# A change to a kernel

A Trainium2 kernel in raw Bass. Each change is traced through the code before it is run; then its result is given, and at the end why.

## The inputs

From the reference program:

~~~python
D_MODEL = 1024
BATCH = 1
SEQ = 1024
DEPTH = 2
GDN_HEADS = 4
GDN_HEAD_DIM = 128
GDN_WIDTH = GDN_HEADS * GDN_HEAD_DIM
GDN_CHUNK = 64
SHORT_CONV = 4
SSD_HEADS = 8
SSD_HEAD_DIM = 64
SSD_WIDTH = SSD_HEADS * SSD_HEAD_DIM
SSD_GROUPS = 2
SSD_STATE = 128
SSD_CHUNK = 64
SSD_XBC = SSD_WIDTH + 2 * SSD_GROUPS * SSD_STATE
HY_SPLITS = (GDN_WIDTH, GDN_WIDTH, GDN_WIDTH, GDN_WIDTH, GDN_HEADS, GDN_HEADS, SSD_WIDTH, SSD_XBC, SSD_HEADS)
HY_IN = sum(HY_SPLITS)
HY_OUT = GDN_WIDTH + SSD_WIDTH
NSA_HEADS = 16
NSA_KV_GROUPS = 2
NSA_HEAD_DIM = 64
NSA_KV = NSA_KV_GROUPS * NSA_HEAD_DIM
CMP_BLOCK = 32
CMP_STRIDE = 16
CMP_HIDDEN = 256
SEL_BLOCK = 64
SEL_TOPK = 6
WINDOW = 512
Q_BLOCK = 64
NSA_SPLITS = (NSA_HEADS * NSA_HEAD_DIM,) + (NSA_KV,) * 6 + (3 * NSA_HEADS,)
NSA_IN = sum(NSA_SPLITS)
NSA_OUT = NSA_HEADS * NSA_HEAD_DIM
D_FF = 256 * ((8 * D_MODEL // 3 + 255) // 256)
FFN_CONV = 3
EPS = 1e-6
SEL_FORCE = 1e9
kernel_name = 'hybrid_gdn_ssd_nsa_convffn'
~~~

The reference program's inputs, by name, type and shape:

~~~text
x: float32 [1, 1024, 1024]
norm_mix: float32 [2, 1024]
norm_ffn: float32 [2, 1024]
norm_final: float32 [1024]
hy_w_in: float32 [1, 1024, 3600]
gdn_conv: float32 [1, 4, 1536]
gdn_a_log: float32 [1, 4]
gdn_dt_bias: float32 [1, 4]
gdn_norm: float32 [1, 128]
ssd_conv: float32 [1, 4, 1024]
ssd_conv_bias: float32 [1, 1024]
ssd_a_log: float32 [1, 8]
ssd_dt_bias: float32 [1, 8]
ssd_d: float32 [1, 8]
ssd_norm: float32 [1, 512]
hy_w_out: float32 [1, 1024, 1024]
nsa_w_in: float32 [1, 1024, 1840]
cmp_pos_k: float32 [1, 32, 64]
cmp_w1_k: float32 [1, 2048, 256]
cmp_w2_k: float32 [1, 256, 64]
cmp_pos_v: float32 [1, 32, 64]
cmp_w1_v: float32 [1, 2048, 256]
cmp_w2_v: float32 [1, 256, 64]
nsa_w_out: float32 [1, 1024, 1024]
ffn_w_up: float32 [2, 1024, 5632]
ffn_conv: float32 [2, 3, 5632]
ffn_conv_bias: float32 [2, 5632]
ffn_w_down: float32 [2, 2816, 1024]
~~~

## The kernel

This version passes the check below. Parts that the changes do not touch are left out, as marked.

~~~python
import concourse.bass as bass
from concourse import mybir
from contextlib import ExitStack
UPTO = 99
def hybrid_nsa_program(nc, x, norm_mix, norm_ffn, norm_final, hy_w_in, gdn_conv, gdn_a_log, gdn_dt_bias,
                       gdn_norm, ssd_conv, ssd_conv_bias, ssd_a_log, ssd_dt_bias, ssd_d, ssd_norm, hy_w_out,
                       nsa_w_in, cmp_pos_k, cmp_w1_k, cmp_w2_k, cmp_pos_v, cmp_w1_v, cmp_w2_v, nsa_w_out,
                       ffn_w_up, ffn_conv, ffn_conv_bias, ffn_w_down, out):
    f32, f32r, i32 = mybir.dt.float32, mybir.dt.float32r, mybir.dt.int32
    ALU, ACT, AX = mybir.AluOpType, mybir.ActivationFunctionType, mybir.AxisListType
    P = 128
    SEQ, DM = x.shape[1], x.shape[2]
    MT = DM // P
    TT = SEQ // P
# ... lines 15 to 19 left out
    FT = DFF // P
    GROUPS = [(0, 8), (8, 7), (15, 7)]
    H16, DH, JH, NG = 16, 64, 8, 2
    NC = (SEQ - 32) // 16 + 1
    NB = SEQ // 64
    BIG = 1e30
    C_MIX, C_FFN, C_FIN, C_GCONV, C_SCONV, C_SBIAS = 0, 2 * MT, 4 * MT, 5 * MT, 5 * MT + 48, 5 * MT + 80
    C_FCONV = 128
    C_FBIAS = C_FCONV + 6 * 2 * FT
# ... lines 29 to 35 left out
    with ctx:
        def sb(name, shape, dt=f32):
            return ctx.enter_context(nc.sbuf_tensor(name, shape, dt))
        def sem(name):
            return ctx.enter_context(nc.semaphore(name))
        with nc.sbuf_tensor("YH", [P, MT, SEQ], f32r) as YH, nc.sbuf_tensor("YL", [P, MT, SEQ], f32r) as YL:
            pass
        Z = sb("Z", [P, 2 * MT, SEQ])
# ... lines 44 to 47 left out
        WL = sb("WL", [P, 2, MT, P], f32r)
        with nc.sbuf_tensor("MH", [P, 8, SEQ], f32r) as MH, nc.sbuf_tensor("ML", [P, 8, SEQ], f32r) as ML:
            pass
        X = sb("X", [P, 19, SEQ])
        XF = X[:, :, :].rearrange("p m n -> p (m n)")
        PTF = sb("PTF", [P, C_POS + 32])
        IDENT, ONES = sb("IDENT", [P, P]), sb("ONES", [P, P])
        UT = sb("UT", [P, P])
        GWH, GWL = sb("GWH", [P, MT, 48], f32r), sb("GWL", [P, MT, 48], f32r)
        ALOG, DTB, DSK = sb("ALOG", [P, NH]), sb("DTB", [P, NH]), sb("DSK", [P, 4])
        EPSC = sb("EPSC", [P, 2])
        SM = sb("SM", [P, 12, 96])
        SMF = SM[:, :, :].rearrange("p k n -> p (k n)")
        GATE = SMF[:, 384:768].rearrange("p (c n) -> p c n", c=TT)
        BB = SMF[:, 0:2 * TT * NB].rearrange("p (i b) -> p i b", b=NB)
# ... lines 63 to 69 stand in the diff
        W1 = [ZF[:, i * 4096:(i + 1) * 4096].rearrange("p (l n) -> p l n", l=16) for i in range(2)]
        KV2 = [Z[:, 8 + 2 * i:10 + 2 * i, :] for i in range(2)]
        BLK = [ZF[:, (12 + 2 * i) * SEQ:(12 + 2 * i) * SEQ + 16 * NG * NC].rearrange("p (l g n) -> p l g n", l=16, g=NG)
               for i in range(2)]
        H1 = X[:, 9, 0:4 * NG * NC].rearrange("p (f n) -> p f n", f=4)
        KCM = X[:, 9, 512:512 + NG * NC].rearrange("p (g n) -> p g n", g=NG)
        VCM = X[0:NC, 9, 640:768].rearrange("p (g n) -> p g n", g=NG)
        CS = [X[:, 10, i * 512:i * 512 + JH * NC].rearrange("p (h n) -> p h n", h=JH) for i in range(2)]
        CB = [X[:, 12, i * 512:i * 512 + JH * NC].rearrange("p (h n) -> p h n", h=JH) for i in range(2)]
        PTC = [X[0:NC, 8, :], X[0:NC, 18, :]]
        IMPP = ZF[:, 0:16 * 65].rearrange("p (i n) -> p i n", i=16)
        NDC = Z[:, 2, 0:TT * NC].rearrange("p (c n) -> p c n", c=TT)
        VI, MUL, ADD = [Z[:, 3, i * 128:(i + 1) * 128].rearrange("p (c b) -> p c b", c=TT) for i in range(3)]
        IMP = Z[:, 3, 512:768].rearrange("p (i b) -> p i b", i=16)
# ... lines 84 to 107 stand in the diff
        GWR = SMF[:, 0:MT * 48].rearrange("p (k n) -> p k n", k=MT)
        XI = SMF[:, 9 * 96:9 * 96 + 2 * P].rearrange("p (a n) -> p a n", a=2).bitcast(i32)
        PS = ctx.enter_context(nc.psum_tensor("PS", [P, 8, HALF], f32))
        PSF = PS[:, :, :].rearrange("p b n -> p (b n)")
        def ps_pair(a):
            return PSF[:, (4 + 2 * a) * HALF:(6 + 2 * a) * HALF]
        def X2(ap, k):
            return ap[:, k * SEQ:(k + 1) * SEQ]
        def out_tile(k):
            return 8 + k
        def gemm_ps(slot):
            return PSF[:, slot * 1024:slot * 1024 + 1024]
        xt_scratch = nc.dram_tensor("xt_scratch", [P, MT * SEQ], f32).ap()
        w_loaded = [sem("w_loaded0"), sem("w_loaded1")]
        (w_split, gemm_done, psum_free, x_loaded, par_loaded, vec_loaded, gw_loaded, gw_split, consts, par_t, pt_ready,
         xt_ready, xt_used, sq_ready, sq_used, ss_ready, rt_ready, yf_ready, yh_ready, y_ready,
         spilled, restored, xt_used_odd, w_hi, cn_mul, act_chain, dve_chain, pool_chain) = [sem(n) for n in (
# ... lines 125 to 127 left out
        (tap_ready, conv_act, cn_sq, cn_ss, cn_rt, gp_ready, sm_a, sm_v, gam_ready, lv_ready, ij_ready) = [sem(n) for n in (
            "tap_ready conv_act cn_sq cn_ss cn_rt gp_ready sm_a sm_v gam_ready lv_ready ij_ready").split()]
        (bc_ready, bc_eg, bc_dif, kk_ready, qk_ready, kt_ready, vt_ready, dif_ready, dec_ready, eg_ready, dmask,
         tmask, a_ready, qkm_ready, kdone, vb_ready, qd_ready, bm_ready, m_ready, mt0_ready, t1_ready, t1_sb, xt_done,
         mt_ready, wk_ready, nwk_ready, u_ready, u_sb, o_ready, o_sb, m2_ready, mt2_ready, s_ready) = [sem("gdn_" + n) for n in (
             "bc_ready bc_eg bc_dif kk_ready qk_ready kt_ready vt_ready dif_ready dec_ready eg_ready dmask "
             "tmask a_ready qkm_ready kdone vb_ready qd_ready bm_ready m_ready mt0_ready t1_ready t1_sb xt_done "
             "mt_ready wk_ready nwk_ready u_ready u_sb o_ready o_sb m2_ready mt2_ready s_ready").split()]
        (on_sq, on_ss, on_rt, za_act) = [sem("za_" + n) for n in "sq ss rt act".split()]
        (sbc_ready, sbc_eg, sbc_dif, cb_ready, btok_ready, xtok_ready, sdt_raw, sdt_exp, seg_ready, sdt_mask, ce_ready,
         w_ready, xd_ready, xe_ready, btok_sb, y_done, yb_ready, st_ready, hd_ready, hs_ready, zb_act, gn_sq,
         gn_ss, gn_rt, gn_done, os_hi) = [sem("ssd_" + n) for n in (
             "bc_ready bc_eg bc_dif cb_ready btok_ready xtok_ready dt_raw dt_exp eg_ready dt_mask ce_ready "
             "w_ready xd_ready xe_ready btok_sb y_done yb_ready st_ready hd_ready hs_ready zb_act gn_sq "
             "gn_ss gn_rt gn_done os_hi").split()]
        (f_tap, f_tap2, f_silu, f_mid, f_hi, f_lo, h_chain) = [sem("ffn_" + n) for n in "tap tap2 silu mid hi lo h_chain".split()]
        (n_half, v_t, v_sb, k2_loaded, w1_loaded, w2_loaded, blk_ready, h1_ready, h1_sb, kv_ready, kv_sb, slopes_ready,
         ndc_ready, cb_bias, cs_ready, c_sub, c_exp, c_p, c_t, c_pt, co_ready, co_sb, imp_c, gate_e, gate_ready,
         bb_ready) = [sem("nsa_" + n) for n in (
             "half v_t v_sb k2_loaded w1_loaded w2_loaded blk_ready h1_ready h1_sb kv_ready kv_sb slopes_ready "
# ... lines 148 to 156 stand in the diff
        T0_, T1_, T2_, T3_ = (small(k) for k in range(7, 11))
        BEG = small(11, GH)
        GP = X[:, 17, 0:TT * 16].rearrange("p (c n) -> p c n", c=TT)
        def chunk(c):
            return slice(c * P, (c + 1) * P)
# ... lines 162 to 188 left out
        HF = H[:, :, :].rearrange("p m n -> p (m n)")
# ... lines 190 to 209 left out
        par_pieces = []
        for row, src in stage_rows:
            at = 0
            while at < src.shape[0]:
                s_, r_ = divmod(row + at, P)
# ... lines 215 to 231 stand in the diff
        block = ctx.enter_context(nc.Block())
        @block.sync
        def _(sp):
            for tt in range(TT):
                sp.dma_start(Z[:, tt, :], x[0, chunk(tt), :]).then_inc(x_loaded, 16)
# ... lines 237 to 239 left out
            def load(n, slot, src):
                if not isinstance(n, int) or n >= 2:
                    sp.wait_ge(w_split, n - 1)
                sp.dma_start(WR[:, slot, 0:src.shape[1], :], src).then_inc(w_loaded[slot], 16)
# ... lines 244 to 277 left out
            if UPTO >= 4:
# ... lines 279 to 284 left out
                for dst, src in ((KS2, 10), (KW2, 12)):
                    for g, part in enumerate((lower, upper)):
                        for half in (lower, upper):
                            sp.dma_start(X[half, dst[g], :], X[part, src, :]).then_inc(k2_loaded, 16)
                sp.wait_ge(gp_ready, 2)
                for i in range(2):
                    for g, part in enumerate((lower, upper)):
                        sp.dma_start(KV2[i][lower, g, :], X[part, 8 + i, :]).then_inc(k2_loaded, 16)
                        sp.dma_start(KV2[i][upper, g, 0:SEQ - 1], X[part, 8 + i, 1:SEQ]).then_inc(k2_loaded, 16)
# ... lines 294 to 302 left out
            if UPTO == 99:
                for tt in range(TT):
                    sp.wait_ge(fout_sb, tt + 1)
                    sp.dma_start(out[0, chunk(tt), :], X[:, tt, :]).then_inc(out_stored, 16)
                sp.wait_ge(out_stored, 16 * TT)
# ... lines 308 to 312 left out
        def _(pool):
            n_chain = [0]
            def link(ins):
                n_chain[0] += 1
                ins.then_inc(pool_chain, 1)
                pool.wait_ge(pool_chain, n_chain[0])
            link(pool.memset(IDENT[:, :], 0.0))
            pool.affine_select(out=IDENT[:, :], in_=IDENT[:, :], compare_op=ALU.not_equal, fill=1.0, base=0,
                               pattern=[[-1, P]], channel_multiplier=1).then_inc(consts, 1)
            link(pool.memset(ONES[:, :], 1.0))
            pool.affine_select(out=UT[:, :], in_=ONES[:, :], compare_op=ALU.is_ge, fill=0.0, base=0,
                               pattern=[[1, P]], channel_multiplier=-1).then_inc(consts, 1)
            pool.iota(XI[:, 0, :], pattern=[[1, P]], base=0, channel_multiplier=0).then_inc(ij_ready, 1)
            pool.iota(XI[:, 1, :], pattern=[[0, P]], base=0, channel_multiplier=1).then_inc(ij_ready, 1)
            def split(n, slot, k, loads):
                pool.wait_ge(w_loaded[slot], loads)
                if not isinstance(n, int) or n >= 2:
                    pool.wait_ge(gemm_done, n - 1)
                pool.tensor_tensor(WH[:, slot, 0:k, :], WR[:, slot, 0:k, :], ONES[:, :].unsqueeze(1).broadcast_to([P, k, P]),
                                   ALU.mult).then_inc(w_hi, 1)
                pool.wait_ge(w_hi, n + 1)
                pool.tensor_tensor(WL[:, slot, 0:k, :], WR[:, slot, 0:k, :], WH[:, slot, 0:k, :].bitcast(f32),
                                   ALU.subtract).then_inc(w_split, 1)
# ... lines 336 to 358 left out
            def prep(c):
# ... lines 360 to 369 left out
                pool.tensor_tensor(heads4(QD_[p]), qv[:, :, chunk(c)], heads4(EG_[p]), ALU.mult).then_inc(qd_ready, 1)
# ... lines 371 to 432 left out
            y_lower(2, 3 * MT)
            splits(U_NSA + 2, 12)
            splits(U_NOUT, 2)
            for h in range(H16):
                g, j = divmod(h, JH)
# ... lines 438 to 443 stand in the diff
            link(pool.affine_select(out=NDC, in_=NDC, compare_op=ALU.is_ge, fill=-BIG, base=-31,
                                    pattern=[[P, TT], [-16, NC]], channel_multiplier=1))
            pool.iota(VI[0:64], pattern=[[-2, TT], [1, NB]], base=0, channel_multiplier=0,
                      allow_small_or_imprecise_dtypes=True).then_inc(ndc_ready, 1)
            pool.wait_ge(ndc_ready, 1)
            pool.iota(VI[64:P], pattern=[[-2, TT], [1, NB]], base=-1, channel_multiplier=0,
# ... lines 450 to 452 left out
            pool.affine_select(out=TRI, in_=TRI, compare_op=ALU.is_gt, fill=0.0, base=0,
                               pattern=[[1, NB], [-1, NB]], channel_multiplier=0).then_inc(ndc_ready, 1)
            link(pool.memset(IMPP, 0.0))
            pool.wait_ge(k2_loaded, 16 * 16)
            pool.wait_ge(slopes_ready, 1)
            for it in range(NG * TT):
                g, qt = divmod(it, TT)
                if it >= 2:
                    pool.wait_ge(cs_ready, it - 1)
                pool.tensor_tensor(CB[it % 2], NDC[:, qt, :].unsqueeze(1).broadcast_to([P, JH, NC]),
                                   SLOPE[:, g * JH:(g + 1) * JH].unsqueeze(2).broadcast_to([P, JH, NC]), ALU.mult).then_inc(cb_bias, 1)
            pool.wait_ge(bb_ready, 2)
            link(pool.iota(NDB, pattern=[[1, SEQ]], base=-(SEQ - P), channel_multiplier=-1, allow_small_or_imprecise_dtypes=True))
            link(pool.affine_select(out=NDB, in_=NDB, compare_op=ALU.is_ge, fill=-BIG, base=SEQ - P,
                                    pattern=[[-1, SEQ]], channel_multiplier=1))
# ... lines 468 to 490 stand in the diff
            ffn_splits(1, 3, 4 * MT)
        @block.scalar
        def _(act):
            n_chain = [0]
            def link(ins):
                n_chain[0] += 1
                ins.then_inc(act_chain, 1)
                act.wait_ge(act_chain, n_chain[0])
            def norm(r, n0=None):
# ... lines 500 to 508 left out
                act.activation(X[:, 16, :], PSF[:, 4 * HALF:6 * HALF], ACT.Sqrt, scale=1.0 / DM, bias=EPSC[:, 0:1]).then_inc(rt_ready, 1)
            def norm_upper(r):
                for m in range(MT):
                    act.wait_ge(yf_ready, r * MT + m + 1)
                    act.activation(YH[:, m, :], X[:, 17 + m % 2, :], ACT.Copy).then_inc(yh_ready, 1)
            for dst, src in par_pieces:
                act.dma_start(dst, src).then_inc(par_loaded, 16)
            for dst, src, lo in ((ALOG, gdn_a_log, 0), (ALOG, ssd_a_log, GH), (DTB, gdn_dt_bias, 0), (DTB, ssd_dt_bias, GH)):
                n = src.shape[1]
                act.dma_start(dst[:, lo:lo + n], src[0].partition_broadcast(P)).then_inc(vec_loaded, 16)
            for half in range(2):
                act.dma_start(DSK[half * 64:half * 64 + 64, :], ssd_d[0, half::2].partition_broadcast(64), allow_slow_non_contiguous=True).then_inc(vec_loaded, 16)
            for m in range(0, MT, 2):
                act.wait_ge(xt_ready, m + 1)
                act.activation(H[:, m, :], gemm_ps(0), ACT.Copy).then_inc(xt_used, 1)
            norm(0)
            norm_upper(0)
            def conv_tap(n, tile, wcol, bcol):
                act.wait_ge(gemm_done, n + 1)
                bias = 0.0 if bcol is None else PTF[:, bcol:bcol + 1]
                act.activation(X[:, tile, :], gemm_ps(n % 2), ACT.Identity, scale=PTF[:, wcol:wcol + 1], bias=bias).then_inc(tap_ready, 1)
                act.wait_ge(psum_free, n + 1)
                act.activation(X[:, tile, :], X[:, tile, :], ACT.Silu).then_inc(conv_act, 1)
            for n in range(12):
# ... lines 533 to 540 left out
                if 3 <= n <= 10:
# ... lines 542 to 546 left out
                    act.activation(X2(HF, 4 + t % 2), ps_pair(t % 2), ACT.Sqrt, scale=s, bias=EPSC[:, 1:2] if t < 4 else EPSC[:, 0:1]).then_inc(cn_rt, 1)
            act.wait_ge(sm_v, 1)
            link(act.activation(T0_, T0_, ACT.Abs))
            act.activation(T0_, T0_, ACT.Exp, scale=-1.0).then_inc(sm_a, 1)
            act.activation(BETA[:, :, 0:GH], BETA[:, :, 0:GH], ACT.Exp, scale=-1.0).then_inc(sm_a, 1)
            act.wait_ge(vec_loaded, 96)
            act.activation(ALOG[:, :], ALOG[:, :], ACT.Exp).then_inc(sm_a, 1)
# ... lines 554 to 556 left out
            act.activation(EGT, GAM, ACT.Exp).then_inc(sm_a, 1)
            act.activation(EL, T0_, ACT.Exp).then_inc(sm_a, 1)
            act.activation(EGL, T1_, ACT.Exp).then_inc(sm_a, 1)
            def prep(c):
                p = c % 2
                act.wait_ge(dif_ready, 2 * c + 1)
                act.activation(A_[p], A_[p], ACT.Exp, scale=-1.0).then_inc(dec_ready, 1)
                act.wait_ge(dif_ready, 2 * c + 2)
                act.activation(DT_[p], DT_[p], ACT.Exp).then_inc(dec_ready, 1)
                if c >= 2:
                    act.wait_ge(u_ready, c - 1)
                act.activation(EG_[p], PS[:, 4 + 3 * p, :], ACT.Exp).then_inc(eg_ready, 1)
# ... lines 569 to 593 left out
            for h in range(GH):
# ... lines 595 to 604 left out
                act.activation(X[:, 16, :], gemm_ps(n % 2), ACT.Silu).then_inc(za_act, 1)
                act.wait_ge(on_ss, h + 1)
                act.activation(X[:, 17, :], ps_pair(h % 2), ACT.Sqrt, scale=1.0 / P, bias=EPSC[:, 0:1]).then_inc(on_rt, 1)
# ... lines 608 to 611 left out
            for c in range(TT):
                act.wait_ge(sdt_raw, c + 1)
                act.activation(W8_[c % 2], W8_[c % 2], ACT.Exp).then_inc(sdt_exp, 1)
                if c >= 2:
                    act.wait_ge(y_done, c - 1)
                act.activation(EG8_[c % 2], PSF[:, 0:1024], ACT.Exp).then_inc(seg_ready, 1)
                act.wait_ge(btok_ready, c + 1)
                act.activation(BT_[c % 2][:, 0:256], PS[:, 6, 0:256], ACT.Copy).then_inc(btok_sb, 1)
            for m in range(4):
# ... lines 621 to 624 left out
                act.activation(X[:, 16 + m % 2, :], gemm_ps(n % 2), ACT.Silu).then_inc(zb_act, 1)
# ... lines 626 to 629 left out
                if m % 2 == 1:
                    g = m // 2
                    act.wait_ge(gn_ss, m + 1)
                    act.activation(X[:, 2 + g, :], ps_pair(g), ACT.Sqrt, scale=1.0 / 256, bias=EPSC[:, 0:1]).then_inc(gn_rt, 1)
            for k in range(MT):
                if k >= 4:
                    act.wait_ge(gn_done, k - 3)
                act.activation(YH[:, k, :], X[:, out_tile(k), :], ACT.Copy).then_inc(os_hi, 1)
            def ffn(l, norm_no):
# ... lines 639 to 641 left out
                for first, count in GROUPS:
                    with act.Fori(0, count) as j:
                        act.wait_ge(f_lo, j + (pairs + 1))
                        for s in range(2):
                            act.wait_ge(gemm_done, j * 2 + (n0 + s + 1))
                            tap = C_FCONV + l * 6 * FT + 2 * 2 * FT + s * FT + first
                            act.activation(X[:, 16 + s, :], gemm_ps(s), ACT.Identity, scale=PTF[:, bass.ds(j + tap, 1)],
                                           bias=PTF[:, bass.ds(j + (C_FBIAS + l * 2 * FT + s * FT + first), 1)]).then_inc(f_tap, 1)
# ... lines 650 to 652 left out
                        act.activation(MHF[:, bass.ds(j * SEQ, SEQ)], X[:, 16, :], ACT.Copy).then_inc(f_hi, 1)
# ... lines 654 to 662 left out
            for u in range(14):
                n = U_NSA + u
                act.wait_ge(gemm_done, n + 1)
                act.activation(X[:, u, 0:HALF], gemm_ps(n % 2)[:, 0:HALF], ACT.Copy, scale=DH ** -0.5 if u < MT else 1.0).then_inc(n_half, 1)
            act.wait_ge(gp_ready, 2)
            act.activation(GATE, PS[:, 4, 0:TT * 48].rearrange("p (c n) -> p c n", c=TT), ACT.Exp, scale=-1.0).then_inc(gate_e, 1)
            for i, t in enumerate((VS, VW)):
                act.wait_ge(v_t, i + 1)
                act.activation(X[:, t, :], gemm_ps(i), ACT.Copy).then_inc(v_sb, 1)
            for i in range(4):
                act.wait_ge(h1_ready, i + 1)
                act.wait_ge(k2_loaded, 16 * 16)
                act.activation(H1[:, i, :], PS[:, i, 0:NG * NC], ACT.Silu).then_inc(h1_sb, 1)
            for it in range(NG * TT + 1):
                if it < NG * TT:
                    act.wait_ge(c_sub, it + 1)
                    act.activation(CS[it % 2], CS[it % 2], ACT.Exp).then_inc(c_exp, 1)
                if it >= 1:
                    j = it - 1
                    act.wait_ge(c_t, j + 1)
# ... lines 683 to 701 stand in the diff
            if UPTO < 5:
                return
            ffn(1, 3)
            if UPTO < 99:
                return
            norm(4, U_FFN[1] + 60)
            for tt in range(TT):
                act.wait_ge(ft_ready, tt + 1)
                act.activation(X[:, tt, :], gemm_ps(tt % 2), ACT.Copy).then_inc(fout_sb, 1)
        @block.vector
        def _(dve):
            n_chain = [0]
            def link(ins):
                n_chain[0] += 1
                ins.then_inc(dve_chain, 1)
                dve.wait_ge(dve_chain, n_chain[0])
            def norm_sums(r, m):
# ... lines 719 to 721 left out
                if m == 1:
                    dve.tensor_tensor(X[:, 18, :], X[:, 16, :], X[:, 17, :], ALU.add).then_inc(sq_used, 2)
# ... lines 724 to 742 left out
            for m in range(1, MT, 2):
                dve.wait_ge(xt_ready, m + 1)
                dve.tensor_copy(H[:, m, :], gemm_ps(1)).then_inc(xt_used_odd, 1)
# ... lines 746 to 937 left out
            def ffn(l, norm_no, y0, last):
# ... lines 939 to 942 left out
                for first, count in GROUPS:
# ... lines 944 to 961 left out
                    if first + count < FT:
                        with dve.Fori(0, MT // 2) as m:
                            for s in range(2):
                                dve.wait_ge(gemm_done, m * 2 + (n0 + s + 1))
                                part = HF[:, bass.ds(m * 2 * SEQ + s * SEQ, SEQ)]
# ... lines 967 to 984 left out
            dve.reciprocal(GATE, GATE).then_inc(gate_ready, 1)
            dve.wait_ge(k2_loaded, 16 * 16)
            for i in range(2):
                for g in range(NG):
                    src = bass.AP(KV2[i].tensor, KV2[i].offset + g * SEQ, [list(KV2[i].ap[0]), [2, 16], [16, NC]])
                    dve.tensor_tensor(BLK[i][:, :, g, :], src, PTF[:, C_POS + 16 * i:C_POS + 16 * i + 16].unsqueeze(2).broadcast_to([P, 16, NC]),
                                      ALU.add).then_inc(blk_ready, 1)
            dve.wait_ge(kv_ready, 1)
            dve.tensor_copy(KCM, PS[:, 4, 0:NG * NC].rearrange("p (g n) -> p g n", g=NG)).then_inc(kv_sb, 1)
            dve.tensor_copy(VCM, PS[0:NC, 5, 0:P].rearrange("p (g n) -> p g n", g=NG)).then_inc(kv_sb, 1)
# ... lines 995 to 1001 left out
            def cmp_front(it):
                g, qt = divmod(it, TT)
                cs = CS[it % 2]
                dve.wait_ge(sc_c, it + 1)
# ... lines 1006 to 1009 left out
                dve.tensor_tensor(cs.rearrange("p (e h) n -> p e h n", e=2),
                                  PS[:, banks, 0:4 * NC].rearrange("p e (h n) -> p e h n", h=4),
                                  CB[it % 2].rearrange("p (e h) n -> p e h n", e=2), ALU.add).then_inc(cs_ready, 1)
# ... lines 1013 to 1015 left out
                dve.tensor_tensor(cs, cs, CST[:, 0, :].unsqueeze(2).broadcast_to([P, JH, NC]), ALU.subtract).then_inc(c_sub, 1)
            def cmp_back(it):
# ... lines 1018 to 1022 left out
                dve.tensor_tensor(cs, cs, CST[:, 1, :].unsqueeze(2).broadcast_to([P, JH, NC]), ALU.mult).then_inc(c_p, 1)
                dve.wait_ge(c_p, it + 1)
                dve.tensor_reduce(out=IMPP[:, it, 1:1 + NC], in_=cs.rearrange("p h n -> p n h"), op=ALU.add, axis=AX.X).then_inc(imp_c, 1)
            def cmp_out(it):
                g, qt = divmod(it, TT)
                dve.wait_ge(co_ready, it + 1)
                dst = OACC[:, 4 * g:4 * g + 4, chunk(qt)].rearrange("p m (h d) -> p m h d", h=2)
                gate = GATE[:, qt, g * JH:(g + 1) * JH].rearrange("p (m h) -> p m h", h=2).unsqueeze(3).broadcast_to([P, 4, 2, DH])
                dve.tensor_tensor(dst, PS[:, 6 + it % 2, :].rearrange("p (m h d) -> p m h d", m=4, h=2), gate, ALU.mult).then_inc(co_sb, 1)
# ... lines 1032 to 1044 left out
            dve.wait_ge(imp_c, NG * TT)
            link(dve.tensor_tensor(IMP, cols(1), cols(2), ALU.add))
            link(dve.tensor_tensor(IMP, IMP, cols(3), ALU.add))
            link(dve.scalar_tensor_tensor(out=IMP, in0=IMP, scalar=2.0, in1=cols(0), op0=ALU.mult, op1=ALU.add))
            link(dve.tensor_tensor(IMP, IMP, cols(4), ALU.add))
            for g in range(NG):
                v = IMP[:, g * TT:(g + 1) * TT, :]
                link(dve.tensor_tensor(v, v, MUL, ALU.mult))
                link(dve.tensor_tensor(v, v, ADD, ALU.add))
                vi, vj = v.unsqueeze(3).broadcast_to([P, TT, NB, NB]), v.unsqueeze(2).broadcast_to([P, TT, NB, NB])
                link(dve.tensor_tensor(RGT, vj, vi, ALU.is_gt))
                link(dve.tensor_tensor(REQ, vj, vi, ALU.is_equal))
                link(dve.tensor_tensor(REQ, REQ, TRI.unsqueeze(1).broadcast_to([P, TT, NB, NB]), ALU.mult))
# ... lines 1058 to 1100 stand in the diff
            residual(U_NOUT, 3, UPTO > 4)
            if UPTO < 5:
                return
            ffn(1, 3, 4 * MT, UPTO > 5)
            if UPTO < 99:
                return
            dve.wait_ge(rt_ready, 5)
            link(dve.reciprocal(X[:, 16, :], X[:, 16, :]))
            for m in range(MT):
                dve.scalar_tensor_tensor(out=H[:, m, :], in0=H[:, m, :], scalar=PTF[:, C_FIN + m:C_FIN + m + 1],
                                         in1=X[:, 16, :], op0=ALU.mult, op1=ALU.mult).then_inc(fin_ready, 1)
        @block.tensor
        def _(pe):
# ... lines 1114 to 1382 left out
            def head_part(h):
                return slice(64 * (h % 2), 64 * (h % 2) + 64)
            def cmp_scores(it):
                g, qt = divmod(it, TT)
# ... lines 1387 to 1392 left out
                ins.then_inc(sc_c, 1)
            pe.wait_ge(kv_sb, 2)
            cmp_scores(0)
            for it in range(NG * TT):
                if it + 1 < NG * TT:
                    cmp_scores(it + 1)
                g, qt = divmod(it, TT)
# ... lines 1400 to 1402 left out
                for j in range(JH):
                    ins = pe.transpose(PSF[0:NC, 4 * HALF + j * P:4 * HALF + (j + 1) * P],
                                       CS[it % 2][:, (j % 2) * 4 + j // 2, :], IDENT[:, :])
                ins.then_inc(c_t, 1)
                pe.wait_ge(c_pt, it + 1)
                if it >= 2:
                    pe.wait_ge(co_sb, it - 1)
                for j in range(JH):
# ... lines 1411 to 1461 stand in the diff
                for qt in range(TT):
                    ins = pe.transpose(gemm_ps(m % 2)[:, chunk(qt)], OACC[:, m, chunk(qt)], IDENT[:, :])
                ins.then_inc(ot_ready, 1)
            pe.wait_ge(y_ready2, MT)
            units(U_NOUT, MT)
# ... lines 1467 to 1472 left out
            pe.wait_ge(fin_ready, MT)
            pe.wait_ge(psum_free, 194)
            for tt in range(TT):
                if tt >= 2:
                    pe.wait_ge(fout_sb, tt - 1)
                for m in range(MT):
                    ins = pe.transpose(gemm_ps(tt % 2)[:, chunk(m)], H[:, m, chunk(tt)], IDENT[:, :])
                ins.then_inc(ft_ready, 1)
# ... lines 1481 to 1485 left out
def kernel(**inputs):
# ... lines 1487 to 1492 left out
    for name in _INS:
        a = _np.ascontiguousarray(inputs[name])
        arrays[f"in_{name}_dram"] = a
        args.append(nc.dram_tensor(f"in_{name}_dram", a.shape, _mybir.dt.from_np(a.dtype), kind="ExternalInput").ap())
    for i, (shape, dtype) in enumerate(_OUTS):
        dt = _mybir.dt.from_np(_np.dtype(dtype))
        args.append(nc.dram_tensor(f"out_{i}_dram", shape, dt, kind="ExternalOutput").ap())
# ... lines 1500 to 1502 left out
~~~

## The check

Each version is built for the chip and then run in the instruction-level simulator with its race detector on. The run must end, and the outputs must be finite and agree with the reference within bounds. A version can fail by a data race, a semaphore race, a deadlock, NaN or inf, wrong values, a read of memory that it has not written, or a refusal by the build. The simulator fills memory that was never written with NaN and refuses most reads of bytes that still belong to an earlier tile.

## Change 1, to the kernel above

~~~diff
--- before.py
+++ after.py
@@ -63,7 +63,8 @@
         W2K = SMF[:, 768:1024].rearrange("p (f n) -> p f n", f=2)
         W2V = SMF[:, 1024:1152].rearrange("p (f n) -> p f n", f=2)
         SLOPE = sb("SLOPE", [P, H16])
-        STAT = sb("STAT", [P, 3, 4])
+        STAT = sb("STAT", [P, 3, 8])
+        QSC = sb("QSC", [P, MT])
         CST = sb("CST", [P, 3, JH])
         ZF = Z[:, :, :].rearrange("p m n -> p (m n)")
         KS2, KW2 = (14, 15), (16, 17)
@@ -84,24 +85,30 @@
         TRI = Z[:, 3, 768:1024].rearrange("p (i j) -> p i j", i=NB)
         RGT, REQ = [ZF[:, (4 + 2 * i) * SEQ:(6 + 2 * i) * SEQ].rearrange("p (c i j) -> p c i j", c=TT, i=NB) for i in range(2)]
         OACC = Z[:, 8:16, :]
-        SBH, WBH = [Z[:, 0, :], Z[:, 1, :]], [Z[:, 2, 0:640], Z[:, 3, 0:640]]
-        NDB, NDW = Z[:, 4, :], Z[:, 5, 0:640]
-        SELB = [Z[:, 6, :], Z[:, 7, :]]
-        SR = [X[:, 8, :], X[:, 9, :], X[:, 10, :]]
-        PTR = [X[:, 12, :], X[:, 18, :]]
+        SELB = [ZF[:, i * 9 * P:(i + 1) * 9 * P] for i in range(2)]
+        NDW, NDB = ZF[:, 18 * P:23 * P], Z[:, 3, :]
+        PTR = [ZF[:, (4 + 2 * i) * SEQ:(6 + 2 * i) * SEQ] for i in range(2)]
+        SR = [X[:, 8, :], X[:, 9, :], X[:, 10, :], X[:, 12, :]]
         VS, VW = 11, 13
         slopes = [2.0 ** (-8.0 * (h + 1) / H16) for h in range(H16)]
-        items = [(h, qt, b) for h in range(H16) for qt in range(TT) for b in range(2)]
+        couples = [(g, c, TT - 1 - c) for g in range(NG) for c in range(TT // 2)]
+        pairs_of = [(2 * hp, qt, b) for g, qa, qb in couples for hp in range(g * JH // 2, (g + 1) * JH // 2)
+                    for qt, b in ((qb, 0), (qa, 1), (qb, 1), (qa, 0))]
+        PER_COUPLE = 4 * JH // 2
         def keys_of(qt, b):
             return (0, qt + 1) if b == 0 else (max(qt - 4, 0), min(qt, 4) + 1)
-        item_groups = []
-        n_groups = 0
-        for h_, qt_, b_ in items:
-            item_groups.append(n_groups)
-            n_groups += (keys_of(qt_, b_)[1] + 3) // 4
-        group_owner = [items[n][2] for n in range(len(items)) for _ in range((keys_of(*items[n][1:])[1] + 3) // 4)]
-        def owner_count(g):
-            return sum(1 for o in group_owner[:g + 1] if o == group_owner[g])
+        pair_groups = []
+        group_owner = []
+        for h_, qt_, b_ in pairs_of:
+            pair_groups.append(len(group_owner))
+            group_owner += [b_] * ((2 * keys_of(qt_, b_)[1] + 3) // 4)
+        pair_groups.append(len(group_owner))
+        def owned(g, o):
+            return sum(1 for w in group_owner[:g + 1] if w == o)
+        def selected_bias(p):
+            h, qt, b = pairs_of[p]
+            at = 0 if qt < TT // 2 else TT - 1 - qt + 1
+            return SELB[(p // PER_COUPLE) % 2][:, at * P:(at + qt + 1) * P]
         MHF, MLF = [t[:, :, :].rearrange("p m n -> p (m n)") for t in (MH, ML)]
         LV = X[:, 18, 0:7 * P].rearrange("p (l n) -> p l n", l=7)
         LT = X[:, 18, 7 * P:8 * P]
@@ -148,9 +155,9 @@
              "ndc_ready cb_bias cs_ready c_sub c_exp c_p c_t c_pt co_ready co_sb imp_c gate_e gate_ready "
              "bb_ready").split()]
         (sc_c, y_ready2, wb_ready, selb_ready, sc_ready, neg_ready, p_ready, tr_done, ptg_act, ptg_dve, pv_done, o_used,
-         ot_ready, ot_hi, fin_ready, ft_ready, fout_sb, out_stored) = [sem("att_" + n) for n in (
+         ot_ready, ot_hi, fin_ready, ft_ready, fout_sb, out_stored, q_scaled) = [sem("att_" + n) for n in (
              "sc_c y_ready2 wb_ready selb_ready sc_ready neg_ready p_ready tr_done ptg_act ptg_dve pv_done o_used "
-             "ot_ready ot_hi fin_ready ft_ready fout_sb out_stored").split()]
+             "ot_ready ot_hi fin_ready ft_ready fout_sb out_stored q_scaled").split()]
         def small(k, heads=NH):
             return SM[:, k, 0:TT * heads].rearrange("p (c h) -> p c h", c=TT)
         BETA, GAM, EGT, EL, EGL, DTT, GG = (small(k) for k in range(7))
@@ -215,17 +222,16 @@
                 n_ = min(P - r_, src.shape[0] - at)
                 par_pieces.append((pst[r_:r_ + n_, s_, :], src[at:at + n_, :]))
                 at += n_
-        def evacuate(eng, n):
-            h, qt, b = items[n]
-            tiles = keys_of(qt, b)[1]
-            if n >= 2:
-                eng.wait_ge(pv_done, n - 1)
-            for i in range((tiles + 3) // 4):
-                g = item_groups[n] + i
+        def evacuate(eng, p):
+            h, qt, b = pairs_of[p]
+            tiles = 2 * keys_of(qt, b)[1]
+            if p >= 2:
+                eng.wait_ge(pv_done, p - 1)
+            for i, g in enumerate(range(pair_groups[p], pair_groups[p + 1])):
                 w = min(4, tiles - 4 * i) * P
                 eng.wait_ge(tr_done, g + 1)
-                dst, src = PTR[n % 2][:, i * 512:i * 512 + w], PS[:, 4 + g % 2, 0:w]
-                if b == 0:
+                dst, src = PTR[p % 2][:, i * 512:i * 512 + w], PS[:, 4 + g % 2, 0:w]
+                if group_owner[g] == 0:
                     eng.activation(dst, src, ACT.Copy).then_inc(ptg_act, 1)
                 else:
                     eng.tensor_copy(dst, src).then_inc(ptg_dve, 1)
@@ -438,6 +444,11 @@
                 at = g * JH + (j % 2) * 4 + j // 2
                 ins = pool.memset(SLOPE[:, at:at + 1], slopes[h])
             ins.then_inc(slopes_ready, 1)
+            for m in range(MT):
+                for part in range(2):
+                    pool.wait_ge(slopes_ready, 2 * m + part + 1)
+                    pool.memset(QSC[64 * part:64 * part + 64, m:m + 1], 1.0 / slopes[2 * m + part]).then_inc(slopes_ready, 1)
+            pool.wait_ge(slopes_ready, 1 + H16)
             pool.wait_ge(h1_ready, 4)
             link(pool.iota(NDC, pattern=[[-P, TT], [16, NC]], base=31, channel_multiplier=-1,
                            allow_small_or_imprecise_dtypes=True))
@@ -468,23 +479,19 @@
             link(pool.iota(NDW, pattern=[[1, 640]], base=-512, channel_multiplier=-1, allow_small_or_imprecise_dtypes=True))
             link(pool.affine_select(out=NDW, in_=NDW, compare_op=ALU.is_ge, fill=-BIG, base=512,
                                     pattern=[[-1, 640]], channel_multiplier=1))
-            link(pool.affine_select(out=NDW, in_=NDW, compare_op=ALU.is_gt, fill=-BIG, base=0,
-                                    pattern=[[1, 640]], channel_multiplier=-1))
-            for h in range(H16):
-                g = h // JH
-                if h >= 2:
-                    pool.wait_ge(neg_ready, 2 * TT * (h - 1))
-                link(pool.tensor_scalar(SBH[h % 2], NDB, slopes[h], None, ALU.mult))
-                pool.tensor_scalar(WBH[h % 2], NDW, slopes[h], None, ALU.mult).then_inc(wb_ready, 1)
-                for qt in range(TT):
-                    k = h * TT + qt
-                    if k >= 2:
-                        pool.wait_ge(neg_ready, 2 * (k - 2) + 1)
+            pool.affine_select(out=NDW, in_=NDW, compare_op=ALU.is_gt, fill=-BIG, base=0,
+                               pattern=[[1, 640]], channel_multiplier=-1).then_inc(wb_ready, 1)
+            for c, (g, qa, qb) in enumerate(couples):
+                if c >= 2:
+                    pool.wait_ge(neg_ready, 2 * PER_COUPLE * (c - 1))
+                at = 0
+                for qt in (qa, qb):
                     w = (qt + 1) * P
-                    pool.tensor_tensor(SELB[k % 2][:, 0:w].rearrange("p (b k) -> p b k", k=64),
-                                       SBH[h % 2][:, SEQ - w:SEQ].rearrange("p (b k) -> p b k", k=64),
+                    pool.tensor_tensor(SELB[c % 2][:, at:at + w].rearrange("p (b k) -> p b k", k=64),
+                                       NDB[:, SEQ - w:SEQ].rearrange("p (b k) -> p b k", k=64),
                                        BB[:, g * TT + qt, 0:w // 64].unsqueeze(2).broadcast_to([P, w // 64, 64]),
                                        ALU.add).then_inc(selb_ready, 1)
+                    at += w
             splits(U_NOUT + 2, MT - 2)
             if UPTO < 5:
                 return
@@ -683,19 +690,23 @@
                     if j >= 2:
                         act.wait_ge(co_ready, j - 1)
                     act.activation(PTC[j % 2], PSF[0:NC, 4 * HALF:6 * HALF], ACT.Copy).then_inc(c_pt, 1)
-            def exp_item(n):
-                h, qt, b = items[n]
+            act.wait_ge(slopes_ready, 1 + H16)
+            act.wait_ge(sc_c, NG * TT)
+            for m in range(MT):
+                act.activation(X[:, m, :], X[:, m, :], ACT.Copy, scale=QSC[:, m:m + 1]).then_inc(q_scaled, 1)
+            def exp_pair(p):
+                h, qt, b = pairs_of[p]
                 w = keys_of(qt, b)[1] * P
-                act.wait_ge(neg_ready, n + 1)
-                act.activation(SR[n % 3][:, 0:w], SR[n % 3][:, 0:w], ACT.Exp, scale=-1.0, bias=STAT[:, 0, n % 4:n % 4 + 1],
-                               accum_out=STAT[:, 1, n % 4:n % 4 + 1]).then_inc(p_ready, 1)
-            exp_item(0)
-            exp_item(1)
-            for n in range(len(items)):
-                if items[n][2] == 0:
-                    evacuate(act, n)
-                if n + 2 < len(items):
-                    exp_item(n + 2)
+                for n in (2 * p, 2 * p + 1):
+                    act.wait_ge(neg_ready, n + 1)
+                    act.activation(SR[n % 4][:, 0:w], SR[n % 4][:, 0:w], ACT.Exp, scale=-1.0, bias=STAT[:, 0, n % 8:n % 8 + 1],
+                                   accum_out=STAT[:, 1, n % 8:n % 8 + 1]).then_inc(p_ready, 1)
+            exp_pair(0)
+            for p in range(len(pairs_of)):
+                if pairs_of[p][2] == 0:
+                    evacuate(act, p)
+                if p + 1 < len(pairs_of):
+                    exp_pair(p + 1)
             for m in range(MT):
                 act.wait_ge(ot_ready, m + 1)
                 act.activation(YH[:, m, :], gemm_ps(m % 2), ACT.Copy).then_inc(ot_hi, 1)
@@ -1058,43 +1069,45 @@
                 link(dve.tensor_tensor(RGT, RGT, REQ, ALU.add))
                 link(dve.tensor_reduce(out=v, in_=RGT, op=ALU.add, axis=AX.X))
                 dve.tensor_scalar(BB[:, g * TT:(g + 1) * TT, :], v, 5.5, -BIG, ALU.is_ge, ALU.mult).then_inc(bb_ready, 1)
-            def bias_item(n):
-                h, qt, b = items[n]
+            def bias_pair(p):
+                h, qt, b = pairs_of[p]
                 w = keys_of(qt, b)[1] * P
-                dve.wait_ge(sc_ready, n + 1)
                 if b == 0:
-                    dve.wait_ge(selb_ready, h * TT + qt + 1)
-                    bias = SELB[(h * TT + qt) % 2][:, 0:w]
+                    dve.wait_ge(selb_ready, 2 * (p // PER_COUPLE) + 2)
                 else:
-                    dve.wait_ge(wb_ready, h + 1)
-                    bias = WBH[h % 2][:, 640 - w:640]
-                if n >= 3:
-                    dve.wait_ge(tr_done, item_groups[n - 2])
-                dve.tensor_tensor_reduce(out=SR[n % 3][:, 0:w], in0=gemm_ps(n % 2)[:, 0:w], in1=bias, scale=-1.0, scalar=3e38,
-                                         op0=ALU.add, op1=ALU.min, accum_out=STAT[:, 0, n % 4:n % 4 + 1]).then_inc(neg_ready, 1)
-            def out_item(n):
-                h, qt, b = items[n]
-                o = OACC[:, h // 2, qt * P + (h % 2) * DH:qt * P + (h % 2) * DH + DH]
-                dve.wait_ge(p_ready, n + 1)
-                scale = STAT[:, 2, n % 4:n % 4 + 1]
-                link(dve.reciprocal(scale, STAT[:, 1, n % 4:n % 4 + 1]))
-                link(dve.tensor_tensor(scale, scale, GATE[:, qt, (1 + b) * H16 + h:(1 + b) * H16 + h + 1], ALU.mult))
-                dve.wait_ge(pv_done, n + 1)
-                if n >= 1:
-                    dve.wait_ge(o_used, n)
-                dve.scalar_tensor_tensor(out=o, in0=PS[:, 6 + n % 2, 0:DH], scalar=STAT[:, 2, n % 4:n % 4 + 1], in1=o,
-                                         op0=ALU.mult, op1=ALU.add).then_inc(o_used, 1)
+                    dve.wait_ge(wb_ready, 1)
+                bias = selected_bias(p) if b == 0 else NDW[:, 640 - w:640]
+                for n in (2 * p, 2 * p + 1):
+                    dve.wait_ge(sc_ready, n + 1)
+                    if p >= 2:
+                        dve.wait_ge(tr_done, pair_groups[p - 1])
+                    dve.tensor_tensor_reduce(out=SR[n % 4][:, 0:w], in0=gemm_ps(n % 2)[:, 0:w], in1=bias, scale=-slopes[h + n % 2],
+                                             scalar=3e38, op0=ALU.add, op1=ALU.min,
+                                             accum_out=STAT[:, 0, n % 8:n % 8 + 1]).then_inc(neg_ready, 1)
+            def out_pair(p):
+                h, qt, b = pairs_of[p]
+                at = (2 * p) % 8
+                dve.wait_ge(p_ready, 2 * p + 2)
+                scale = STAT[:, 2, at:at + 2]
+                link(dve.reciprocal(scale, STAT[:, 1, at:at + 2]))
+                link(dve.tensor_tensor(scale, scale, GATE[:, qt, (1 + b) * H16 + h:(1 + b) * H16 + h + 2], ALU.mult))
+                dve.wait_ge(pv_done, p + 1)
+                if p >= 1:
+                    dve.wait_ge(o_used, 2 * p)
+                for i in range(2):
+                    o = OACC[:, h // 2, qt * P + i * DH:qt * P + i * DH + DH]
+                    dve.scalar_tensor_tensor(out=o, in0=PS[:, 6 + p % 2, i * DH:i * DH + DH], scalar=STAT[:, 2, at + i:at + i + 1], in1=o,
+                                             op0=ALU.mult, op1=ALU.add).then_inc(o_used, 1)
             dve.wait_ge(co_sb, NG * TT)
-            bias_item(0)
-            bias_item(1)
-            for n in range(len(items)):
-                if items[n][2] == 1:
-                    evacuate(dve, n)
-                if n + 2 < len(items):
-                    bias_item(n + 2)
-                if n >= 1:
-                    out_item(n - 1)
-            out_item(len(items) - 1)
+            bias_pair(0)
+            for p in range(len(pairs_of)):
+                if p + 1 < len(pairs_of):
+                    bias_pair(p + 1)
+                if pairs_of[p][2] == 1:
+                    evacuate(dve, p)
+                if p >= 1:
+                    out_pair(p - 1)
+            out_pair(len(pairs_of) - 1)
             for m in range(MT):
                 dve.wait_ge(ot_hi, m + 1)
                 dve.tensor_tensor(YL[:, m, :], gemm_ps(m % 2), YH[:, m, :].bitcast(f32), ALU.subtract).then_inc(y_ready2, 1)
@@ -1411,51 +1424,58 @@
                     ins = pe.matmul(PS[:, 6 + it % 2, j * DH:(j + 1) * DH], PTC[it % 2][:, j * P:(j + 1) * P], VCM[:, g, :],
                                     start=True, stop=True)
                 ins.then_inc(co_ready, 1)
-            def scores(n):
-                h, qt, b = items[n]
+            def scores(p):
+                h, qt, b = pairs_of[p]
                 first, tiles = keys_of(qt, b)
-                keys = X[head_part(h), (KS2, KW2)[b][h // JH], first * P:(first + tiles) * P]
-                if n >= 2:
-                    pe.wait_ge(neg_ready, n - 1)
+                kt = (KS2, KW2)[b][h // JH]
+                if p >= 1:
+                    pe.wait_ge(neg_ready, 2 * p)
                 for a in range(0, tiles * P, HALF):
                     e = min(tiles * P, a + HALF)
-                    ins = pe.matmul(gemm_ps(n % 2)[:, a:e], X[head_part(h), h // 2, chunk(qt)], keys[:, a:e], start=True, stop=True)
-                ins.then_inc(sc_ready, 1)
-            def turn(n):
-                h, qt, b = items[n]
+                    for i in range(2):
+                        part = head_part(h + i)
+                        ins = pe.matmul(gemm_ps(i)[:, a:e], X[part, h // 2, chunk(qt)], X[part, kt, first * P + a:first * P + e],
+                                        start=True, stop=True)
+                        if e == tiles * P:
+                            ins.then_inc(sc_ready, 1)
+            def turn(p):
+                h, qt, b = pairs_of[p]
                 tiles = keys_of(qt, b)[1]
-                pe.wait_ge(p_ready, n + 1)
-                for i in range((tiles + 3) // 4):
-                    g = item_groups[n] + i
+                for i, g in enumerate(range(pair_groups[p], pair_groups[p + 1])):
                     if g >= 2:
-                        pe.wait_ge((ptg_act, ptg_dve)[group_owner[g - 2]], owner_count(g - 2))
-                    for t in range(4 * i, min(4 * i + 4, tiles)):
-                        ins = pe.transpose(PS[:, 4 + g % 2, (t - 4 * i) * P:(t - 4 * i + 1) * P], SR[n % 3][:, t * P:(t + 1) * P], IDENT[:, :])
+                        o = group_owner[g - 2]
+                        pe.wait_ge((ptg_act, ptg_dve)[o], owned(g - 2, o))
+                    for k in range(4 * i, min(4 * i + 4, 2 * tiles)):
+                        j, t = divmod(k, tiles)
+                        if k == 0 or t == 0:
+                            pe.wait_ge(p_ready, 2 * p + j + 1)
+                        ins = pe.transpose(PS[:, 4 + g % 2, (k - 4 * i) * P:(k - 4 * i + 1) * P],
+                                           SR[(2 * p + j) % 4][:, t * P:(t + 1) * P], IDENT[:, :])
                     ins.then_inc(tr_done, 1)
-            def values(n):
-                h, qt, b = items[n]
+            def values(p):
+                h, qt, b = pairs_of[p]
                 first, tiles = keys_of(qt, b)
                 g = h // JH
-                last = item_groups[n] + (tiles + 3) // 4 - 1
-                pe.wait_ge((ptg_act, ptg_dve)[b], owner_count(last))
-                if n >= 2:
-                    pe.wait_ge(o_used, n - 1)
-                for t in range(tiles):
-                    ins = pe.matmul(PS[:, 6 + n % 2, 0:DH], PTR[n % 2][:, t * P:(t + 1) * P],
-                                    X[:, (VS, VW)[b], (first + t) * P + g * DH:(first + t) * P + g * DH + DH],
-                                    start=(t == 0), stop=(t == tiles - 1))
+                pe.wait_ge((ptg_act, ptg_dve)[b], owned(pair_groups[p + 1] - 1, b))
+                if p >= 2:
+                    pe.wait_ge(o_used, 2 * (p - 1))
+                for i in range(2):
+                    for t in range(tiles):
+                        ins = pe.matmul(PS[:, 6 + p % 2, i * DH:i * DH + DH], PTR[p % 2][:, (i * tiles + t) * P:(i * tiles + t + 1) * P],
+                                        X[:, (VS, VW)[b], (first + t) * P + g * DH:(first + t) * P + g * DH + DH],
+                                        start=(t == 0), stop=(t == tiles - 1))
                 ins.then_inc(pv_done, 1)
             pe.wait_ge(co_sb, NG * TT)
+            pe.wait_ge(q_scaled, MT)
             scores(0)
-            scores(1)
-            for n in range(len(items)):
-                if n + 2 < len(items):
-                    scores(n + 2)
-                turn(n)
-                if n >= 1:
-                    values(n - 1)
-            values(len(items) - 1)
-            pe.wait_ge(o_used, len(items))
+            for p in range(len(pairs_of)):
+                if p + 1 < len(pairs_of):
+                    scores(p + 1)
+                turn(p)
+                if p >= 1:
+                    values(p - 1)
+            values(len(pairs_of) - 1)
+            pe.wait_ge(o_used, 2 * len(pairs_of))
             for m in range(MT):
                 if m >= 2:
                     pe.wait_ge(y_ready2, m - 1)
~~~

### Trace

1. Hunks in order.
- STAT grows to [P,3,8]; QSC [P,MT] is new.
- SELB, NDW, NDB and PTR move inside Z; SR becomes X tiles 8, 9, 10, 12; tile lists become `pairs_of`, `pair_groups`, `selected_bias`.
- Semaphore `q_scaled` is added.
- `evacuate` works per pair, through banks 4 and 5.
- Pool: QSC memsets on `slopes_ready`, `wb_ready` once, SELB per couple.
- ACT: query tiles X 0-7 scaled by QSC; `exp_pair`.
- DVE: `bias_pair` with `scale=-slopes[...]`, `out_pair`.
- PE: `scores`, `turn`, `values` per pair, banks 0-3, 4-5, 6-7.

2. Space. Printed and implied tensors: Z 65536 B, X 77824, H presumably 32768, WR/WH/WL presumably 24576, so 200704. PTF is 2176 (C_POS presumably 512), IDENT/ONES/UT 1536, GWH/GWL 3072, SM 4608, ALOG/DTB 96, DSK 16, EPSC 8, SLOPE 64, STAT 96, QSC 32, CST 96: 11800. The sum is 212504 against about 208 KiB. Growth is 48 + 32 = 80 B. H, WR, WH and C_POS stand in lines left out, so the total is only probable, but a few hundred bytes remain.

3. Z layout in columns of ZF. SELB[0] 0-1152, SELB[1] 1152-2304, NDW 2304-2944, NDB 3072-4096, PTR[0] 4096-6144, PTR[1] 6144-8192, OACC 8192 on. No two overlap. Do they hit old live data? IMPP (0-1040), NDC (2048-2552), VI/MUL/ADD/IMP/TRI (row 3), RGT/REQ (rows 4-7). Pool starts NDB only after `pool.wait_ge(bb_ready, 2)`, which follows the linked DVE steps that read IMPP, MUL, ADD, TRI, RGT. NDC's last reader is Pool's CB product, whose `cb_bias` leads to `cs_ready`, then `imp_c`, then `bb_ready`. PTR is first written after `tr_done`, which follows `neg_ready` and so the ranking. Each is ordered by semaphores.

4. X tiles. SR[3] = X 12 held CB; DVE itself consumed CB, and `dve.wait_ge(co_sb, NG * TT)` follows. X 12 as DMA source for KW2 finished at `k2_loaded` 256, awaited before CB was written. X 8 held PTC, read by PE before `co_ready`. X 9 held KCM/VCM, also read before the last `co_ready`. X 10 held CS, read by transposes before `c_t`. All precede `co_sb` 16.

5. `slopes_ready`. SLOPE's last memset makes it 1. The QSC loop waits 2m+part+1: m=0 part 0 waits 1 and makes 2; m=3 part 1 waits 8 and makes 9; m=7 part 1 waits 16 and makes 17. Final waits ask for 1 + 16 = 17. One engine increments, one at a time, so no other increment can satisfy a wait. Each column m has both 64-partition halves written, in the head order `head_part` uses.

6. Query scaling. Could the in-place write beat a compressed-score read? `act.wait_ge(sc_c, NG * TT)` needs all 16; PE completes matmuls in order according to the Trainium skill, so an increment on the last one covers them. PE then waits `q_scaled` 8 before `scores(0)`. ACTIVATE accepts per-partition scale pointers by the Trainium skill; Copy with such a pointer is not refused by anything shown, though its operand handling is special, a small residual doubt.

7. Arithmetic. Before: out = -(s+bias). Now -slope*(s/slope + d + B). The old use forces the scale to apply to the sum, and the min to the scaled value, because Exp uses -SR + min. n=2p uses slopes[h], 2p+1 uses slopes[h+1]. Masks: up to -2e30, times 2^-8 at least 3.9e27 in size, finite, and exp gives 0. The diagonal stays unmasked. NDB column SEQ-w+k gives k - 128qt - p, the correct negative distance.

8. SELB places. Couple (g,2,5): qa=2 at 0, width 3 tiles; qb=5 at 3 tiles, width 6. `selected_bias`: qt=5 gives 8-5=3, qt=2 gives 0. Total 9 tiles. Couple c=2 waits neg_ready 32 = couple 0's 16 pairs; c=7 waits 192. DVE waits `selb_ready` 2c+2, both halves. Correct.

9. Scores. `scores(p)` waits neg_ready 2p, so pair p-1 has left banks 0-3. The halves interleave: head h in banks 0-1, h+1 in banks 2-3. Different row tiles into one bank? No, the two use different banks. `sc_ready` goes 2p+1 then 2p+2 and DVE reads only the finished head's banks.

10. SR and STAT reuse. `bias_pair(p)` waits tr_done pair_groups[p-1], all groups of pair p-2, the previous holder of those two slots. STAT slot n%8 was last used four pairs earlier; `exp_pair(p)` follows bias_pair(p), which DVE issues after out_pair(p-3), whose reciprocal is linked. STAT row 2 is protected by `o_used` 2p in each out_pair.

11. Transposes. For 8 tiles a pair has 16 blocks, 4 groups, 2048 columns: PTR's size exactly. For 5 tiles: k=0..9, groups of 4, 4, 2; block k=5 has j=1, t=0 and waits p_ready 2p+2. `values` reads (i*tiles+t), the same k. Group g waits for owner's count at g-2, so bank 4 or 5 is empty. PTR reuse: `pv_done` p-1 means values(p-2) finished.

12. Values. Bank 6+p%2 holds columns 0-64 and 64-128, one group after the other; the second start clears only bits, the first sum is already complete. `o_used` 2(p-1) covers out_pair(p-2). OACC is updated with the wait o_used 2p before, so the same tile's second branch sees the first.

13. Does any cycle arise? Take p=1 (b=1, DVE): PE issues scores(2), needing neg 4; DVE finished bias_pair(1) in its p=0 trip. Then bias_pair(2) needs tr_done of pair 0, which turn(0) gives. DVE evacuate(1) drains turn(1), then out_pair(0) needs pv_done 1 from values(0), after turn(1). Middle p=3 (b=0): ACT evacuates 3 before exp_pair(4); turn(3) needs only exp_pair(3). bias_pair(4) needs scores(4), already issued before turn(3). Last p=127: no next scores, values(127) waits o_used 252 = out_pair(125), in trip 126. PE's final wait is o_used 256 = 2*128. No cycle closes.

14. After the loop ACT writes YH over SELB/PTR: PE's o_used 256 wait precedes `ot_ready`, so every reader is done; Pool's NDB reads ended with selb_ready 16.

15. No fault was found. The riskiest access is the in-place query scaling, closed by `act.wait_ge(sc_c, NG * TT)` and `pe.wait_ge(q_scaled, MT)`. Residual doubt lies in the tight space total and the Copy scale pointer; the forecast is a pass.

Verdict before the run: it passes the check (chance of passing: 86 in 100).

### Result

The version passed the check.

## Why change 1 passed

A near version failed with a data race:

~~~text
RaceCondition: Serialization hazard (Pool instruction with Q7 core 4 writing SBUF partitions 64-79 then Pool instruction with Q7 core 0 writing SBUF partitions 64-79): the earlier instruction is Pool instruction #423 and engine Pool is only synchronized with Pool instructions through #406 when the current instruction issues; two Q7 cores both reading, or both writing, the same 16 SBUF partitions at the same time can corrupt data and hang the Pool engine (seen on trn2 hardware). Make the Pool engine wait for the earlier instruction's completion before it issues the current one.
Earlier instruction:
[cut]
~~~

From that version to this one:

~~~diff
--- before.py
+++ after.py
@@ -445,7 +445,9 @@
                 ins = pool.memset(SLOPE[:, at:at + 1], slopes[h])
             ins.then_inc(slopes_ready, 1)
-            for h in range(H16):
-                ins = pool.memset(QSC[64 * (h % 2):64 * (h % 2) + 64, h // 2:h // 2 + 1], 1.0 / slopes[h])
-            ins.then_inc(slopes_ready, 1)
+            for m in range(MT):
+                for part in range(2):
+                    pool.wait_ge(slopes_ready, 2 * m + part + 1)
+                    pool.memset(QSC[64 * part:64 * part + 64, m:m + 1], 1.0 / slopes[2 * m + part]).then_inc(slopes_ready, 1)
+            pool.wait_ge(slopes_ready, 1 + H16)
             pool.wait_ge(h1_ready, 4)
             link(pool.iota(NDC, pattern=[[-P, TT], [16, NC]], base=31, channel_multiplier=-1,
@@ -689,5 +691,5 @@
                         act.wait_ge(co_ready, j - 1)
                     act.activation(PTC[j % 2], PSF[0:NC, 4 * HALF:6 * HALF], ACT.Copy).then_inc(c_pt, 1)
-            act.wait_ge(slopes_ready, 2)
+            act.wait_ge(slopes_ready, 1 + H16)
             act.wait_ge(sc_c, NG * TT)
             for m in range(MT):
~~~

The riskiest place is the QSC fill. SLOPE is filled by memsets over all 128 partitions, so Q7 core 4 writes partitions 64-79. A memset on `QSC[64 * part:64 * part + 64, m:m + 1]` with part 1 starts at 64, and cores are counted from there, so core 0 writes 64-79.

The Trainium skill's GPSIMD page states that consecutive Pool instructions are no barrier between Q7 cores: each core goes on when its own share is done. The message supplies the deciding rule: two cores writing the same 16 partitions at once can corrupt data and hang the engine.

The near version's `for h in range(H16)` loop had no wait. Its message names core 4, then core 0, on 64-79; the earlier instruction, #423, is likely the last SLOPE memset, since a QSC memset at start 0 stops at partition 63.

Here `pool.wait_ge(slopes_ready, 2 * m + part + 1)` stands before every memset. The first waits for 1, the last SLOPE memset; the last waits for 16. `pool.wait_ge(slopes_ready, 1 + H16)` then holds the full-partition iota on NDC until 17. The kernel before the change kept SLOPE memsets at start 0 and put `pool.wait_ge(ndc_ready, 1)` before `VI[64:P]`.

On a chip. No chip run of this version is shown, and a pass in the simulator leaves that open.

The trace in hindsight. The forecast was right. Step 5 decided it: its counts 1 to 17 are the waits that close the risk, but it tested them only as semaphore counts and never asked which Q7 core writes partitions 64-79.

Step 13 is false in "turn(3) needs only exp_pair(3)". `turn` also waits `(ptg_act, ptg_dve)[o]` for group g-2. Pair 3 is one group, and pair 2 has three, so this is a wait on DVE's `evacuate`. No cycle follows: `evacuate(2)` needs turn(2), issued earlier.

Step 2 rested on sizes of H, WR and WH in lines left out; the pass settles the space doubt and, in the simulator, the Copy scale pointer.

To carry over. When added Pool instructions start at a partition other than that of their Pool neighbours, count the Q7 cores from each start partition, and look for a completion wait between any two where different cores write the same 16 partitions.
